# A change to a kernel

A Trainium2 kernel in Tile for eight cores. Each change is traced through the code before it is run; then its result is given, and at the end why.

## The inputs

From the reference program:

~~~python
D_MODEL = 2048
BATCH = 1
SEQ = 512
DEPTH = 1
MIX_WIDTH = D_MODEL
ATTN_WIDTH = MIX_WIDTH // 2
LRU_WIDTH = MIX_WIDTH - ATTN_WIDTH
HEAD_DIM = 128
N_ATTN_HEADS = ATTN_WIDTH // HEAD_DIM
N_LRU_BLOCKS = 8
LRU_BLOCK = LRU_WIDTH // N_LRU_BLOCKS
CONV_WIDTH = 4
LRU_C = 8.0
Q_BLOCK = 128
D_FF = -(-8 * D_MODEL // (3 * 256)) * 256
IN_WIDTH = 3 * ATTN_WIDTH + 2 * LRU_WIDTH
RMS_EPS = 1e-6
kernel_name = "hymba_stickbreak_rglru_swiglu_sandwich"
_drawn_inputs = setup_float32
def setup_float32(seed: int = 0) -> dict:
    key = jax.random.key(0)
    ks = jax.random.split(key, 20)
    f32 = jnp.float32
    def normal(k, shape, fan_in):
        return jax.random.normal(k, shape, f32) * (fan_in ** -0.5)
    def gain(k, shape):
        return 1.0 + 0.02 * jax.random.normal(k, shape, f32)
    def small(k, shape):
        return 0.01 * jax.random.normal(k, shape, f32)
    x = jax.random.normal(ks[0], (BATCH, SEQ, D_MODEL), f32)
    u = jax.random.uniform(ks[10], (DEPTH, LRU_WIDTH), f32, 0.9, 0.999)
    a0 = u ** (1.0 / LRU_C)
    lru_lambda = jnp.log(a0) - jnp.log1p(-a0)
    return {
        "x": x,
        "pre_mix_norm": gain(ks[1], (DEPTH, D_MODEL)),
        "post_mix_norm": gain(ks[2], (DEPTH, D_MODEL)),
        "pre_ffn_norm": gain(ks[3], (DEPTH, D_MODEL)),
        "post_ffn_norm": gain(ks[4], (DEPTH, D_MODEL)),
        "w_in": normal(ks[5], (DEPTH, D_MODEL, IN_WIDTH), D_MODEL),
        "conv_w": normal(ks[6], (DEPTH, CONV_WIDTH, LRU_WIDTH), CONV_WIDTH),
        "conv_b": small(ks[7], (DEPTH, LRU_WIDTH)),
        "w_rgate": normal(ks[8], (DEPTH, N_LRU_BLOCKS, LRU_BLOCK, LRU_BLOCK), LRU_BLOCK),
        "b_rgate": small(ks[9], (DEPTH, LRU_WIDTH)),
        "w_igate": normal(ks[11], (DEPTH, N_LRU_BLOCKS, LRU_BLOCK, LRU_BLOCK), LRU_BLOCK),
        "b_igate": small(ks[12], (DEPTH, LRU_WIDTH)),
        "lru_lambda": lru_lambda,
        "attn_out_norm": gain(ks[13], (DEPTH, ATTN_WIDTH)),
        "lru_out_norm": gain(ks[14], (DEPTH, LRU_WIDTH)),
        "w_out": normal(ks[15], (DEPTH, MIX_WIDTH, D_MODEL), MIX_WIDTH),
        "w_ffn_gate": normal(ks[16], (DEPTH, D_MODEL, D_FF), D_MODEL),
        "w_ffn_up": normal(ks[17], (DEPTH, D_MODEL, D_FF), D_MODEL),
        "w_ffn_down": normal(ks[18], (DEPTH, D_FF, D_MODEL), D_FF),
    }
def setup_float32(seed=0):
    import zlib
    import numpy as np
    out = dict(_drawn_inputs(seed))
    spreads = {}
    factors = {'post_mix_norm': 3.351,
     'pre_ffn_norm': 3.552,
     'post_ffn_norm': 17.421,
     'b_rgate': 26.828,
     'b_igate': 8.0,
     'attn_out_norm': 15.42,
     'lru_out_norm': 16.86}
    for name, (base, spread) in spreads.items():
        noise = np.random.default_rng([zlib.crc32(name.encode()), seed]).standard_normal(out[name].shape)
        drawn = base * np.exp(spread * noise) if base else spread * noise
        out[name] = __import__('jax').numpy.asarray(drawn.astype(out[name].dtype))
    for name, factor in factors.items():
        out[name] = (out[name] * factor).astype(out[name].dtype)
    return out
def setup_inputs():
    return {k: jnp.asarray(v).astype(jnp.bfloat16) for k, v in setup_float32(0).items()}
~~~

## The kernel

This version passes the check below. Parts that the changes do not touch are left out, as marked.

~~~python
import concourse.bass as bass
from concourse import mybir
from contextlib import ExitStack
BF = mybir.dt.bfloat16
F32 = mybir.dt.float32
I32 = mybir.dt.int32
ACT = mybir.ActivationFunctionType
ALU = mybir.AluOpType
AX = mybir.AxisListType.X
ALL = ("core_a", "core_b", "hbm")
GROUPS = [list(range(8))]
EPS = 1e-6
GELU_K = 0.7978845608028654
def input_shard_spec():
    return {
        "w_out": (None, None, ALL),
        "w_ffn_gate": (None, None, ALL),
        "w_ffn_up": (None, None, ALL),
        "w_ffn_down": (None, None, ALL),
        "conv_w": (None, None, ALL),
        "conv_b": (None, ALL),
        "w_rgate": (None, ALL, None, None),
# ... lines 23 to 31 left out
def kernel(tc, ins, outs):
# ... lines 33 to 36 left out
    V = nc.vector
    S = nc.scalar
    PE = nc.tensor
    SP = nc.sync
    def hold(later, earlier, why):
        tc.add_manual_dep(later.ins, earlier.ins.name,
                          mybir.DependencyInfo(mybir.DependencyClass.Sync, mybir.DependencyReason.DATA), reason=why)
    with ExitStack() as top:
        top.enter_context(tc.manual_schedule())
        P = top.enter_context(tc.sbuf_pool(name="perm", bufs=1))
        w_gu = P.tile([128, 16, 1408], BF, name="w_gu")
        XT = [P.tile([128, 8, 516], BF, name=f"XT{h}") for h in range(2)]
        x1m = P.tile([128, 4, 256], BF, name="x1m")
        xcol = P.tile([128, 4, 256], BF, name="xcol")
        Y = [P.tile([128, 8, 520], BF, name=f"Y{h}") for h in range(2)]
        M = [P.tile([128, 8, 524], BF, name=f"M{h}") for h in range(2)]
        mgd = P.tile([128, 4, 256], BF, name="mgd")
        g1bc = P.tile([128, 256], BF, name="g1bc")
        g3bc = P.tile([128, 256], BF, name="g3bc")
        gpre = P.tile([128, 16], F32, name="gpre")
        vec = P.tile([128, 10], F32, name="vec")
        gffn = P.tile([128, 18], F32, name="gffn")
        ident = P.tile([128, 128], BF, name="ident")
        identf = P.tile([128, 128], F32, name="identf")
        onesf = P.tile([128, 128], F32, name="onesf")
        ones1 = P.tile([128, 1], BF, name="ones1")
        onesb = P.tile([128, 128], BF, name="onesb")
        sxx = P.tile([128, 4], F32, name="sxx")
        halfc = P.tile([128, 8], F32, name="halfc")
        epsc = P.tile([128, 1], F32, name="epsc")
        tiny = P.tile([128, 1], F32, name="tiny")
        R1 = P.tile([128, 256], BF, name="R1")
        R2 = [P.tile([128, 256], F32, name=f"R2_{h}") for h in range(2)]
        r1 = [P.tile([128, 2], F32, name=f"r1_{h}") for h in range(2)]
        hmsg = P.tile([128, 5, 256], BF, name="hmsg0")
        hmix = [P.tile([64, 256], BF, name=f"hmix{h}") for h in range(2)]
        PS = top.enter_context(tc.psum_pool(name="ps", bufs=1))
        def acc(name, shape=(128, 256), dt=F32):
            return PS.tile(list(shape), dt, name=name, tag="acc", bufs=5)
        def tpb(name, shape, dt=BF):
            return PS.tile(list(shape), dt, name=name, tag="tp", bufs=3)
        ph1 = ExitStack()
        A = ph1.enter_context(tc.sbuf_pool(name="phaseA", bufs=1))
        w_out_sb = [A.tile([128, 8, 256], BF, name=f"w_out{i}") for i in range(2)]
        wing = {n: A.tile([128, 16, 128], BF, name=f"w_{n}") for n in "xgqkv"}
        gidx = {"q": 0, "k": 1, "v": 2, "x": 3, "g": 4}
        xg = [A.tile([128, 16, 256], BF, name=f"xg{h}") for h in range(2)]
        msgX = [A.tile([128, 516], BF, name=f"msgX{h}") for h in range(2)]
        Rbc = A.tile([128, 512], F32, name="Rbc")
        negones = A.tile([128, 128], BF, name="negones")
        Ltri = A.tile([128, 128], BF, name="Ltri")
        zeros = A.tile([128, 128], BF, name="zeros")
        maskT = A.tile([128, 128], BF, name="maskT")
        rcol = A.tile([128, 4], F32, name="rcol")
        hb = A.tile([128, 2], F32, name="hb")
        la = A.tile([128, 4], F32, name="la")
        c4 = A.tile([128, 2], F32, name="c4")
        dcw = A.tile([128, 4, 128], BF, name="dcw")
        wr = A.tile([128, 128], BF, name="wr")
        wi = A.tile([128, 128], BF, name="wi")
        rowA = A.tile([16, 128], BF, name="rowA")
        rowB = A.tile([10, 128], BF, name="rowB")
        rowC = A.tile([18, 128], BF, name="rowC")
        qT = A.tile([128, 512], BF, name="qT")
        kT = A.tile([128, 512], BF, name="kT")
        vt = A.tile([128, 4, 128], BF, name="vt")
        xl = A.tile([128, 3 + 512], BF, name="xl")
        ph0 = ExitStack()
        cc = ph0.enter_context(tc.collective(replica_groups=GROUPS, shared_outs=[t[:] for t in (*XT, *Y, *M)], sems=6))
        sX, sY, sM = cc.sems[0:2], cc.sems[2:4], cc.sems[4:6]
# ... lines 107 to 109 left out
        S.dma_start(out=rowA[:], in_=ins["pre_mix_norm"][0, :].rearrange("(k p) -> k p", p=128))
        S.dma_start(out=rowB[7:8, :], in_=ins["lru_lambda"][0:1, :])
        S.dma_start(out=rowB[0:4, :], in_=ins["conv_w"][0, :, :])
# ... lines 113 to 134 left out
        T = ph1.enter_context(tc.sbuf_pool(name="temps", bufs=1))
        def load_w(n, after=None):
# ... lines 137 to 140 left out
        def load_wo(i, after=None):
            d = SP.dma_start(out=w_out_sb[i][:], in_=ins["w_out"][0, i * 1024:(i + 1) * 1024, :].rearrange("(k p) f -> p k f", p=128))
            if after is not None:
                hold(d, after, "load behind an exchange")
        pieces = [("w_ffn_gate", 0, 320, 0), ("w_ffn_up", 256, 448, 320), ("w_ffn_up", 0, 256, 512),
                  ("w_ffn_gate", 320, 704, 768), ("w_ffn_up", 448, 704, 1152)]
        def load_gu(p, k0, k1, after=None):
            n, a, b, o = pieces[p]
            d = SP.dma_start(out=w_gu[:, k0:k1, o:o + b - a],
                             in_=ins[n][0, k0 * 128:k1 * 128, a:b].rearrange("(k p) f -> p k f", p=128))
            if after is not None:
                hold(d, after, "load behind an exchange")
# ... lines 153 to 159 left out
        def hs(h):
            return slice(h * 256, (h + 1) * 256)
        def rsqrt_pool(dst, src, n):
            g.tensor_tensor(out=dst, in0=src, in1=halfc[:, 0:n], op=ALU.pow)
        def rows_to_cols(row, n, dst):
            ps = tpb("rows", (128, n))
            PE.transpose(ps[:], row[0:n, :], ident[0:n, 0:n])
            V.tensor_copy(dst[:, 0:n], ps[:])
# ... lines 168 to 182 left out
        def warm(n):
            wp = tpb("warm", (128, 512), F32)
            for _ in range(n):
                PE.matmul(wp[:], onesb[:], onesb[:].unsqueeze(1).to_broadcast([128, 4, 128]), start=True, stop=True)
        xtp = {}
        def x_transpose(h):
            xtp[h] = tpb("xtp", (128, 2, 256))
            for t in range(2):
                for j in range(2):
                    PE.transpose(xtp[h][:, j, t * 128:(t + 1) * 128], xcol[:, 2 * h + t, j * 128:(j + 1) * 128], ident[:])
        def x_send(h):
            d = V.tensor_copy(msgX[h][:, 0:512], xtp[h][:].rearrange("p j f -> p (j f)"))
            cc.remote_dma_broadcast_einops(XT[h][:].bitcast(I32), msgX[h][:].bitcast(I32), remote_sem=sX[h], repeat="R p f -> S p R f")
            return d
        def x_t(h, kt):
            return XT[h][:, kt // 2, (kt % 2) * 256:(kt % 2) * 256 + 256]
        def x_gain(h, k0, k1, every=3):
            for kt in range(k0, k1):
                if kt % every == every - 1:
                    S.activation(out=xg[h][:, kt, :], in_=x_t(h, kt), func=ACT.Copy, scale=gpre[:, kt:kt + 1])
                else:
                    V.tensor_scalar(out=xg[h][:, kt, :], in0=x_t(h, kt), scalar1=gpre[:, kt:kt + 1], scalar2=None, op0=ALU.mult)
        def x_ffn_gain(h, kts, act=False):
            for kt in kts:
                if act:
                    S.activation(out=x_t(h, kt), in_=x_t(h, kt), func=ACT.Copy, scale=gffn[:, kt:kt + 1])
                else:
                    V.tensor_scalar(out=x_t(h, kt), in0=x_t(h, kt), scalar1=gffn[:, kt:kt + 1], scalar2=None, op0=ALU.mult)
        dgx = {}
        def row_scale(h, part):
            c = slice(2 * h, 2 * h + 2)
            if part == 0:
                V.tensor_reduce(out=sxx[:, c], in_=XT[h][:, :, 512:516].bitcast(F32).rearrange("p r f -> p f r"), axis=AX, op=ALU.add)
                S.activation(out=rcol[:, c], in_=sxx[:, c], func=ACT.Ln, scale=1.0 / 2048, bias=epsc[:])
                S.activation(out=rcol[:, c], in_=rcol[:, c], func=ACT.Exp, scale=-0.5)
            elif part == 1:
                dgx[h] = T.tile([128, 2, 128], F32, name="dgx")
                for t in range(2):
                    V.tensor_scalar(out=dgx[h][:, t, :], in0=identf[:], scalar1=rcol[:, 2 * h + t:2 * h + t + 1], scalar2=None, op0=ALU.mult)
            else:
                psr = tpb("psr", (128, 256), F32)
                PE.matmul(psr[:], onesf[:], dgx[h][:].rearrange("p t f -> p (t f)"), start=True, stop=True)
                V.tensor_copy(Rbc[:, hs(h)], psr[:])
        def project(n, h, ps=None, k0=0, k1=16):
            if ps is None:
                ps = acc(f"p{n}{h}")
            for kt in range(k0, k1):
                PE.matmul(ps[:], wing[n][:, kt, :], xg[h][:, kt, :], start=kt == 0, stop=kt == 15)
            return ps
        def evac_x(h, ps):
            V.tensor_tensor(out=xl[:, 3 + h * 256:3 + (h + 1) * 256], in0=ps[:], in1=Rbc[:, hs(h)], op=ALU.mult)
        def evac_q(h, ps):
            V.scalar_tensor_tensor(out=qT[:, hs(h)], in0=ps[:], scalar=128.0 ** -0.5, in1=Rbc[:, hs(h)], op0=ALU.mult, op1=ALU.mult)
        def evac_k(h, ps):
            V.tensor_tensor(out=kT[:, hs(h)], in0=ps[:], in1=Rbc[:, hs(h)], op=ALU.mult)
        def project_v(h):
            ps = acc(f"pv{h}", (128, 2, 128))
            for t in range(2):
                for kt in range(16):
                    PE.matmul(ps[:, t, :], xg[h][:, kt, t * 128:(t + 1) * 128], wing["v"][:, kt, :], start=kt == 0, stop=kt == 15)
            return ps
        def evac_v(h, ps):
            for t in range(2):
                V.tensor_scalar(out=vt[:, 2 * h + t, :], in0=ps[:, t, :], scalar1=rcol[:, 2 * h + t:2 * h + t + 1], scalar2=None, op0=ALU.mult)
        def ltile(name, dt=F32, bufs=1):
            return T.tile([128, 256], dt, name=name, tag=name, bufs=bufs)
        def conv(h):
            ps = acc("conv")
            for k in range(4):
                PE.matmul(ps[:], dcw[:, k, :], xl[:, k + h * 256:k + h * 256 + 256], start=k == 0, stop=k == 3)
            xc = ltile("xc", BF)
            V.tensor_scalar(out=xc[:], in0=ps[:], scalar1=convb, scalar2=None, op0=ALU.add)
            return xc
        def gates_mm(xc):
            gr = acc("gr")
            PE.matmul(gr[:], wr[:], xc[:], start=True, stop=True)
            gi = acc("gi")
            PE.matmul(gi[:], wi[:], xc[:], start=True, stop=True)
            return gr, gi
        def gates_act(gr, gi, xc):
            tr, ti, av, th, a2 = ltile("tr"), ltile("ti"), ltile("av"), ltile("th"), ltile("a2")
            S.activation(out=tr[:], in_=gr[:], func=ACT.Tanh, scale=0.5, bias=hb[:, 0:1])
            S.activation(out=ti[:], in_=gi[:], func=ACT.Tanh, scale=0.5, bias=hb[:, 1:2])
            S.activation(out=a2[:], in_=tr[:], func=ACT.Exp, scale=c4[:, 1:2], bias=c4[:, 1:2])
            S.activation(out=th[:], in_=tr[:], func=ACT.Tanh, scale=c4[:, 0:1], bias=c4[:, 0:1])
            S.activation(out=av[:], in_=tr[:], func=ACT.Exp, scale=c4[:, 0:1], bias=c4[:, 0:1])
            return av, th, ti, a2
        def gates_v(th, ti, a2, xc):
            V.scalar_tensor_tensor(out=th[:], in0=a2[:], scalar=1.0, in1=th[:], op0=ALU.add, op1=ALU.mult)
            V.scalar_tensor_tensor(out=ti[:], in0=ti[:], scalar=1.0, in1=xc[:], op0=ALU.add, op1=ALU.mult)
        def gelu_in(h, ps):
            gl, g3 = ltile("gl"), ltile("g3")
            V.tensor_tensor(out=gl[:], in0=ps[:], in1=Rbc[:, hs(h)], op=ALU.mult)
            S.activation(out=g3[:], in_=gl[:], func=ACT.Square)
            return gl, g3
        def gelu_u(gl, g3):
            V.scalar_tensor_tensor(out=g3[:], in0=g3[:], scalar=1.0 / 0.044715, in1=gl[:], op0=ALU.add, op1=ALU.mult)
            V.tensor_scalar(out=g3[:], in0=g3[:], scalar1=-80.0 / (2 * 0.044715 * GELU_K), scalar2=None, op0=ALU.max)
        def gelu_act(gl, g3):
            S.activation(out=g3[:], in_=g3[:], func=ACT.Exp, scale=-2.0 * 0.044715 * GELU_K)
            S.activation(out=g3[:], in_=g3[:], func=ACT.Ln, bias=1.0)
            S.activation(out=g3[:], in_=g3[:], func=ACT.Exp, scale=-1.0)
            V.tensor_tensor(out=gl[:], in0=g3[:], in1=gl[:], op=ALU.mult)
        hst = {}
        def scan_act(th):
            S.activation(out=th[:], in_=th[:], func=ACT.Ln, scale=-1.0, bias=tiny[:])
            S.activation(out=th[:], in_=th[:], func=ACT.Exp, scale=0.5)
        def scan_v(h, av, th, ti):
            V.scalar_tensor_tensor(out=ti[:], in0=ti[:], scalar=0.5, in1=th[:], op0=ALU.mult, op1=ALU.mult)
            hst[h] = ltile("hst", bufs=2)
            V.tensor_tensor_scan(out=hst[h][:], data0=av[:], data1=ti[:], initial=0.0 if h == 0 else hst[0][:, 255:256],
                                 op0=ALU.mult, op1=ALU.add)
        def lru_out(h, gl):
            yl = ltile("yl", bufs=2)
            V.tensor_tensor(out=yl[:], in0=hst[h][:], in1=gl[:], op=ALU.mult)
            return yl
# ... lines 299 to 302 left out
        NCOL = [[384], [512, 384]]
        def scores(h, b):
            z = tpb(f"z{h}{b}", (128, 512), F32)
            for kb, q0, q1, c0 in lay[h][b]:
                diag = q0 == kb * 128
                PE.matmul(z[:, c0:c0 + q1 - q0], kT[:, kb * 128:(kb + 1) * 128], qT[:, q0:q1], start=True, stop=not diag)
                if diag:
                    PE.matmul(z[:, c0:c0 + 128], ident[:], maskT[:], start=False, stop=True)
            return z
        def softplus(h, b, z, pool):
            n = NCOL[h][b]
            az = pool.tile([128, n], F32, name=f"az{h}{b}")
            S.activation(out=az[:], in_=z[:, 0:n], func=ACT.Abs)
            S.activation(out=az[:], in_=az[:], func=ACT.Exp, scale=-1.0)
            S.activation(out=az[:], in_=az[:], func=ACT.Ln, bias=1.0)
            return az
        def logs(h, b, z, az, pool):
            n = NCOL[h][b]
            sp = pool.tile([128, n], BF, name=f"sp{h}{b}")
            lb = pool.tile([128, n], F32, name=f"lb{h}{b}")
            V.scalar_tensor_tensor(out=sp[:], in0=z[:, 0:n], scalar=0.0, in1=az[:], op0=ALU.max, op1=ALU.add)
            V.scalar_tensor_tensor(out=lb[:], in0=z[:, 0:n], scalar=0.0, in1=az[:], op0=ALU.min, op1=ALU.subtract)
            return sp, lb
        def suffix(h, b, sps):
            s = tpb(f"s{h}{b}", (128, 512), F32)
            flat = [(bb, e) for bb in range(len(lay[h])) for e in lay[h][bb]]
            for kb, q0, q1, c0 in lay[h][b]:
                later = [(bb, e) for bb, e in flat if e[0] > kb]
                PE.matmul(s[:, c0:c0 + q1 - q0], Ltri[:], sps[b][:, c0:c0 + q1 - q0], start=True, stop=not later)
                for j, (bb, (jb, p0, p1, d0)) in enumerate(later):
                    PE.matmul(s[:, c0 + p0 - q0:c0 + q1 - q0], negones[:], sps[bb][:, d0:d0 + p1 - p0],
                              start=False, stop=j == len(later) - 1)
            return s
        def weights(h, b, s, lb, pool):
            n = NCOL[h][b]
            W = pool.tile([128, n], BF, name=f"W{h}{b}")
            V.tensor_tensor(out=lb[:], in0=s[:, 0:n], in1=lb[:], op=ALU.add)
            S.activation(out=W[:], in_=lb[:], func=ACT.Exp)
            return W
        def attn_out(h, Ws):
            yps = acc(f"y{h}")
            flat = [(b, e) for b in range(len(lay[h])) for e in lay[h][b]]
            for i, (b, (kb, q0, q1, c0)) in enumerate(flat):
                PE.matmul(yps[:, q0 - h * 256:q1 - h * 256], vt[:, kb, :], Ws[b][:, c0:c0 + q1 - q0],
                          start=i == 0, stop=i == len(flat) - 1)
            return yps
        msgY = [T.tile([128, 520], BF, name=f"msgY{h}") for h in range(2)]
        msgM = [T.tile([128, 524], BF, name=f"msgM{h}") for h in range(2)]
        sqt = {}
        def lru_msg(h, yl):
            sqt[h] = T.tile([128, 2, 256], BF, name="sq", bufs=2)
            S.activation(out=sqt[h][:, 1, :], in_=yl[:], func=ACT.Square)
            V.tensor_scalar(out=msgY[h][:, 256:512], in0=yl[:], scalar1=glr, scalar2=None, op0=ALU.mult)
        def attn_msg(h, yps):
            S.activation(out=sqt[h][:, 0, :], in_=yps[:], func=ACT.Square)
            V.tensor_scalar(out=msgY[h][:, 0:256], in0=yps[:], scalar1=gat, scalar2=None, op0=ALU.mult)
        def attn_send(h):
            sps = tpb("sps", (128, 4), F32)
            for t in range(2):
                for br in (1, 0):
                    PE.matmul(sps[:, 2 * t + br:2 * t + br + 1], sqt[h][:, br, t * 128:(t + 1) * 128], ones1[:], start=True, stop=True)
            d = V.tensor_copy(msgY[h][:, 512:520].bitcast(F32), sps[:])
            cc.remote_dma_broadcast_einops(Y[h][:].bitcast(I32), msgY[h][:].bitcast(I32), remote_sem=sY[h], repeat="R p f -> S p R f")
            return d
        def branch_rstd(h):
            st = T.tile([128, 4], F32, name="st", bufs=2)
            r = V.tensor_reduce(out=st[:], in_=Y[h][:, :, 512:520].bitcast(F32).rearrange("p r f -> p f r"), axis=AX, op=ALU.add)
            V.tensor_scalar(out=st[:], in0=st[:], scalar1=1.0 / 1024, scalar2=EPS, op0=ALU.mult, op1=ALU.add)
            g.tensor_tensor(out=st[:], in0=st[:], in1=halfc[:, 0:4], op=ALU.pow)
            return st, r
        def mix_mm(h, t):
            mps = acc(f"m{h}{t}", (128, 512))
            for br in (1, 0):
                for r in range(8):
                    PE.matmul(mps[:, br * 256:(br + 1) * 256], Y[h][:, r, br * 256 + t * 128:br * 256 + (t + 1) * 128],
                              w_out_sb[br][:, r, :], start=r == 0, stop=r == 7)
            return mps
        def mix_stats(h, t, mps, st):
            mst = msgM[h][:, 512:524].bitcast(F32)
            ma = ltile("ma", bufs=2)
            S.activation(out=ma[:], in_=mps[:, 0:256], func=ACT.Copy, scale=st[:, 2 * t:2 * t + 1])
            m = ltile("m", bufs=2)
            V.scalar_tensor_tensor(out=m[:], in0=mps[:, 256:512], scalar=st[:, 2 * t + 1:2 * t + 2], in1=ma[:], op0=ALU.mult, op1=ALU.add)
            mg = mgd[:, 2 * h + t, :]
            V.tensor_tensor(out=mg, in0=m[:], in1=g1bc[:], op=ALU.mult)
            j1 = ltile("junk", BF, bufs=3)
            S.activation(out=j1[:], in_=m[:], func=ACT.Square, accum_out=mst[:, t:t + 1])
            j2 = ltile("junk", BF, bufs=3)
            S.activation(out=j2[:], in_=mg, func=ACT.Square, accum_out=mst[:, 4 + t:5 + t])
            j3 = ltile("junk", BF, bufs=3)
            V.scalar_tensor_tensor(out=j3[:], in0=mg, scalar=1.0, in1=xcol[:, 2 * h + t, :], op0=ALU.mult, op1=ALU.mult,
                                   accum_out=mst[:, 2 + t:3 + t])
        def mix_send(h):
            mtp = tpb("mtp", (128, 2, 256))
            for t in range(2):
                for j in range(2):
                    PE.transpose(mtp[:, j, t * 128:(t + 1) * 128], mgd[:, 2 * h + t, j * 128:(j + 1) * 128], ident[:])
            for j in range(2):
                d = V.tensor_scalar(out=msgM[h][:, j * 256:(j + 1) * 256], in0=mtp[:, j, :], scalar1=g2own[:, j:j + 1], scalar2=None, op0=ALU.mult)
            cc.remote_dma_broadcast_einops(M[h][:].bitcast(I32), msgM[h][:].bitcast(I32), remote_sem=sM[h], repeat="R p f -> S p R f")
            return d
        s3t = {}
        def ffn_scale1(h):
            s3 = P.tile([128, 6], F32, name="s3", tag="s3", bufs=2)
            s3t[h] = s3
            first = V.tensor_reduce(out=s3[:], in_=M[h][:, :, 512:524].bitcast(F32).rearrange("p r f -> p f r"), axis=AX, op=ALU.add)
            u = P.tile([128, 4], F32, name="u", tag="u", bufs=2)
            V.tensor_scalar(out=u[:, 0:2], in0=s3[:, 0:2], scalar1=1.0 / 2048, scalar2=EPS, op0=ALU.mult, op1=ALU.add)
            g.tensor_tensor(out=r1[h][:], in0=u[:, 0:2], in1=halfc[:, 0:2], op=ALU.pow)
            return first
        def ffn_scale1b(h):
            dg = P.tile([128, 2, 128], BF, name="dgb", tag="dgb", bufs=1)
            for t in range(2):
                V.tensor_scalar(out=dg[:, t, :], in0=ident[:], scalar1=r1[h][:, t:t + 1], scalar2=None, op0=ALU.mult)
            rps = tpb("rps", (128, 256), F32)
            PE.matmul(rps[:], onesb[:], dg[:].rearrange("p t f -> p (t f)"), start=True, stop=True)
            V.tensor_copy(R1[:], rps[:])
        def bcast_rows(col, dst):
            dg = P.tile([128, 2, 128], F32, name="dg", tag="dg", bufs=1)
            for t in range(2):
                V.tensor_scalar(out=dg[:, t, :], in0=identf[:], scalar1=col[:, t:t + 1], scalar2=None, op0=ALU.mult)
            rps = tpb("rps", (128, 256), F32)
            PE.matmul(rps[:], onesf[:], dg[:].rearrange("p t f -> p (t f)"), start=True, stop=True)
            V.tensor_copy(dst[:], rps[:])
        def combine(h, r, eng):
            mv = M[h][:, r, 0:512].rearrange("p (j f) -> p j f", j=2)
            xv = XT[h][:, r, 0:512].rearrange("p (j f) -> p j f", j=2)
            eng.tensor_tensor(out=mv, in0=mv, in1=R1[:].unsqueeze(1).to_broadcast([128, 2, 256]), op=ALU.mult)
            eng.tensor_tensor(out=mv, in0=mv, in1=xv, op=ALU.add)
        def x1_own(h):
            for t in range(2):
                V.scalar_tensor_tensor(out=x1m[:, 2 * h + t, :], in0=mgd[:, 2 * h + t, :], scalar=r1[h][:, t:t + 1],
                                       in1=xcol[:, 2 * h + t, :], op0=ALU.mult, op1=ALU.add)
        def ffn_scale2(h):
            s3 = s3t[h]
            u = P.tile([128, 4], F32, name="u", tag="u", bufs=2)
            u1 = u[:, 0:2]
            V.tensor_tensor(out=u1, in0=s3[:, 4:6], in1=r1[h][:], op=ALU.mult)
            V.scalar_tensor_tensor(out=u1, in0=s3[:, 2:4], scalar=2.0, in1=u1, op0=ALU.mult, op1=ALU.add)
            V.tensor_tensor(out=u1, in0=u1, in1=r1[h][:], op=ALU.mult)
            V.tensor_tensor(out=u1, in0=u1, in1=sxx[:, 2 * h:2 * h + 2], op=ALU.add)
            V.tensor_scalar(out=u1, in0=u1, scalar1=0.0, scalar2=1.0 / 2048, op0=ALU.max, op1=ALU.mult)
            V.tensor_scalar(out=u1, in0=u1, scalar1=EPS, scalar2=None, op0=ALU.add)
            g.tensor_tensor(out=u[:, 2:4], in0=u1, in1=halfc[:, 0:2], op=ALU.pow)
            return u
        def ffn_scale2b(h, u):
            bcast_rows(u[:, 2:4], R2[h])
        def gcol(i):
            return 128 * i if i < 2 else 768 + 128 * (i - 2)
        def ucol(i):
            return 512 + 128 * i if i < 2 else (320 + 64 if i == 2 else 1152 + 128 * (i - 3))
        MIX = 256
        def gu_group(h, cols, names, k0=0, k1=16, ps=None):
            if ps is None:
                ps = [acc(f"{n}{h}") for n in names]
            for kt in range(k0, k1):
                for p_, c in zip(ps, cols):
                    PE.matmul(p_[:], w_gu[:, kt, c:c + 128], M[h][:, kt // 2, (kt % 2) * 256:(kt % 2) * 256 + 256], start=kt == 0, stop=kt == 15)
            return ps
        def swiglu(h, gp, up, dst, lo=0, n=128):
            gs = P.tile([128, 256], F32, name="gs", tag="gs", bufs=2)
            us = P.tile([128, 256], BF, name="us", tag="us", bufs=2)
            V.tensor_tensor(out=gs[:n, :], in0=gp, in1=R2[h][0:n, :], op=ALU.mult)
            S.activation(out=gs[:n, :], in_=gs[:n, :], func=ACT.Silu)
            V.tensor_tensor(out=us[:n, :], in0=up, in1=R2[h][lo:lo + n, :], op=ALU.mult)
            return g.tensor_tensor(out=dst, in0=gs[:n, :], in1=us[:n, :], op=ALU.mult)
# ... lines 469 to 473 left out
        for n in "qkgv":
            load_w(n, after=sent_x0)
        rows_to_cols(rowA, 16, gpre)
        warm(3)
        rows_to_cols(rowB, 10, vec)
        small_vectors()
        warm(6)
        SP.dma_start(out=rowC[0:16, :], in_=ins["pre_ffn_norm"][0, :].rearrange("(k p) -> k p", p=128))
        SP.dma_start(out=rowC[16:18, :], in_=ins["pre_ffn_norm"][0, bass.ds(pid_s * 256, 256)].rearrange("(k p) -> k p", p=128))
        SP.dma_start(out=g1bc[:], in_=ins["post_mix_norm"][0:1, :].to_broadcast([128, 256]))
        SP.dma_start(out=g3bc[:], in_=ins["post_ffn_norm"][0:1, :].to_broadcast([128, 256]))
        cc.wait_inc(sX[0], 16, acquire=[XT[0][:]])
        row_scale(0, 0)
        x_gain(0, 0, 6)
        row_scale(0, 1)
        x_gain(0, 6, 16)
        S.preload_act_table_set("exp_and_others")
        px = project("x", 0, None, 0, 12)
        row_scale(0, 2)
        project("x", 0, px, 12, 16)
        evac_x(0, px)
        sent_x1 = x_send(1)
        load_wo(1, after=sent_x1)
        pq = project("q", 0, None, 0, 8)
        xc = conv(0)
        project("q", 0, pq, 8, 12)
        gr, gi = gates_mm(xc)
        project("q", 0, pq, 12, 16)
        av, th, ti, a2 = gates_act(gr, gi, xc)
        evac_q(0, pq)
        gates_v(th, ti, a2, xc)
        S.preload_act_table_set("natural_log_exp_and_others")
        pk = project("k", 0)
        evac_k(0, pk)
        z = scores(0, 0)
        pg = project("g", 0)
        az = softplus(0, 0, z, T)
        gl0, g30 = gelu_in(0, pg)
        scan_act(th)
        sp0, lb0 = logs(0, 0, z, az, T)
        s = suffix(0, 0, [sp0])
        gelu_u(gl0, g30)
        pv = project_v(0)
        rows_to_cols(rowC, 18, gffn)
        W0 = weights(0, 0, s, lb0, T)
        gelu_act(gl0, g30)
        scan_v(0, av, th, ti)
        evac_v(0, pv)
        yl0 = lru_out(0, gl0)
        lru_msg(0, yl0)
        yps = attn_out(0, [W0])
        attn_msg(0, yps)
        cc.wait_inc(sX[1], 16, acquire=[XT[1][:]])
        sent_y0 = attn_send(0)
        load_wo(0, after=sent_y0)
        load_gu(0, 0, 8)
        load_gu(1, 0, 8)
        load_gu(2, 0, 8)
        row_scale(1, 0)
        x_gain(1, 0, 6, 2)
        row_scale(1, 1)
        x_gain(1, 6, 16, 2)
        S.preload_act_table_set("exp_and_others")
        x_ffn_gain(0, range(1, 16, 2), act=True)
        px = project("x", 1, None, 0, 12)
        cc.wait_inc(sY[0], 16, acquire=[Y[0][:]])
        st0, first_y = branch_rstd(0)
        row_scale(1, 2)
        project("x", 1, px, 12, 16)
        evac_x(1, px)
        x_ffn_gain(0, range(0, 8, 2))
        mp0 = mix_mm(0, 0)
        mix_stats(0, 0, mp0, st0)
        mp1 = mix_mm(0, 1)
        pq = project("q", 1, None, 0, 8)
        mix_stats(0, 1, mp1, st0)
        xc = conv(1)
        project("q", 1, pq, 8, 12)
        mix_send(0)
        gr, gi = gates_mm(xc)
        project("q", 1, pq, 12, 16)
        av, th, ti, a2 = gates_act(gr, gi, xc)
        S.preload_act_table_set("natural_log_exp_and_others")
        evac_q(1, pq)
        pk = project("k", 1)
        x_ffn_gain(0, range(8, 16, 2))
        evac_k(1, pk)
        gates_v(th, ti, a2, xc)
        pv = project_v(1)
        zb = scores(1, 1)
        za = scores(1, 0)
        evac_v(1, pv)
        pg = project("g", 1)
        azb = softplus(1, 1, zb, T)
        aza = softplus(1, 0, za, T)
        scan_act(th)
        cc.wait_inc(sM[0], 16, acquire=[M[0][:]])
        first_m = ffn_scale1(0)
        ffn_scale1b(0)
        for p in range(3):
            load_gu(p, 8, 16, after=first_m)
        for p in (3, 4):
            for k0 in (0, 8):
                load_gu(p, k0, k0 + 8)
        for r in range(6):
            combine(0, r, V)
            if r in (0, 2):
                combine(0, 6 + r // 2, g)
            if r == 1:
                gl1, g31 = gelu_in(1, pg)
        mixp, gp, up = gu_group(0, (MIX, gcol(0), ucol(0)), ("mix", "g", "u"))
        spb, lbb = logs(1, 1, zb, azb, T)
        spa, lba = logs(1, 0, za, aza, T)
        sb = suffix(1, 1, [spa, spb])
        sa = suffix(1, 0, [spa, spb])
        u = ffn_scale2(0)
        ffn_scale2b(0, u)
        Wb = weights(1, 1, sb, lbb, T)
        Wa = weights(1, 0, sa, lba, T)
        gelu_u(gl1, g31)
        gelu_act(gl1, g31)
        S.preload_act_table_set("silu_and_others")
        swiglu(0, mixp[0:64, :], mixp[64:128, :], hmix[0][:], lo=64, n=64)
        swiglu(0, gp[:], up[:], hmsg[:, 0, :])
        gp, up = gu_group(0, (gcol(1), ucol(1)), ("g", "u"), 0, 8)
        yps = attn_out(1, [Wa, Wb])
        scan_v(1, av, th, ti)
        yl1 = lru_out(1, gl1)
        lru_msg(1, yl1)
        attn_msg(1, yps)
        gu_group(0, (gcol(1), ucol(1)), ("g", "u"), 8, 16, (gp, up))
        attn_send(1)
        swiglu(0, gp[:], up[:], hmsg[:, 1, :])
        gp, up = gu_group(0, (gcol(2), ucol(2)), ("g", "u"))
        swiglu(0, gp[:], up[:], hmsg[:, 2, :])
        cc.wait_inc(sY[1], 16, acquire=[Y[1][:]])
        st1, _ = branch_rstd(1)
        mp0 = mix_mm(1, 0)
        mix_stats(1, 0, mp0, st1)
        mp1 = mix_mm(1, 1)
        mix_stats(1, 1, mp1, st1)
        x_ffn_gain(1, range(1, 16, 2), act=True)
        gp, up = gu_group(0, (gcol(3), ucol(3)), ("g", "u"), 0, 8)
        sent_m1 = mix_send(1)
        x_ffn_gain(1, range(0, 16, 2))
        x1_own(0)
        gu_group(0, (gcol(3), ucol(3)), ("g", "u"), 8, 16, (gp, up))
        swiglu(0, gp[:], up[:], hmsg[:, 3, :])
        gp, up = gu_group(0, (gcol(4), ucol(4)), ("g", "u"))
        swiglu(0, gp[:], up[:], hmsg[:, 4, :])
        cc.wait_inc(sM[1], 16, acquire=[M[1][:]])
        ph0.close()
        ph1.close()
        B = top.enter_context(tc.sbuf_pool(name="ffn", bufs=1, reuse_waits="tile"))
        H = [B.tile([128, 5, 8, 256], BF, name=f"H{h}") for h in range(2)]
        Hm = [B.tile([64, 8, 256], BF, name=f"Hm{h}") for h in range(2)]
        X1 = [B.tile([128, 8, 2, 256], BF, name=f"X1_{h}") for h in range(2)]
        w_d = B.tile([128, 8, 5, 256], BF, name="w_d")
        w_dm = B.tile([64, 8, 256], BF, name="w_dm")
        Ff = [Y[0][:].rearrange("p r f -> p (r f)"), Y[1][:].rearrange("p r f -> p (r f)")]
        F = [Ff[t // 2][:, (t % 2) * 2080:(t % 2) * 2080 + 2064].rearrange("p (r f) -> p r f", r=8) for t in range(4)]
        hmsgs = [hmsg, B.tile([128, 5, 256], BF, name="hmsg1")]
# ... lines 636 to 642 left out
        with tc.collective(replica_groups=GROUPS, shared_outs=[t[:] for t in (*H, *Hm, *X1, *Y)], sems=16) as c2:
            sems = list(c2.sems)
            def send_h(h, tiles):
                s_ = sems.pop()
                for q in tiles:
                    c2.remote_dma_broadcast_einops(H[h][:, q, :, :], hmsgs[h][:, q, :], remote_sem=s_, repeat="R p f -> S p R f")
                return s_, tiles
            def send_mix(h):
                s_ = sems.pop()
                c2.remote_dma_broadcast_einops(Hm[h][:], hmix[h][:], remote_sem=s_, repeat="R p f -> S p R f")
                return s_
            def send_x1(h):
                s_ = sems.pop()
                c2.remote_dma_broadcast_einops(X1[h][:].rearrange("p r t f -> p r (t f)"), x1m[:, 2 * h:2 * h + 2, :].rearrange("p t f -> p (t f)"),
                                               remote_sem=s_, repeat="R p f -> S p R f")
                return s_
            def arrive_h(h, sm, sent):
                c2.wait_inc(sm, 16, acquire=[Hm[h][:]])
                for s_, tiles in sent:
                    c2.wait_inc(s_, 16 * len(tiles), acquire=[H[h][:, tiles[0]:tiles[-1] + 1, :, :]])
            ffn_scale1(1)
            ffn_scale1b(1)
            for r in range(8):
                combine(1, r, V)
                if r == 4:
                    u = ffn_scale2(1)
            sm0 = send_mix(0)
            hs0 = [send_h(0, [0, 1, 2, 3, 4])]
            sx1 = [send_x1(0)]
            hs1 = []
            for i in range(5):
                if i == 0:
                    mixp, gp, up = gu_group(1, (MIX, gcol(0), ucol(0)), ("mix", "g", "u"))
                    ffn_scale2b(1, u)
                    swiglu(1, mixp[0:64, :], mixp[64:128, :], hmix[1][:], lo=64, n=64)
                    sm1 = send_mix(1)
                else:
                    gp, up = gu_group(1, (gcol(i), ucol(i)), ("g", "u"))
                swiglu(1, gp[:], up[:], hmsgs[1][:, i, :])
                hs1.append(send_h(1, [i]))
                if i == 0:
# ... lines 684 to 686 left out
            arrive_h(1, sm1, hs1)
            for h in range(2):
                c2.wait_inc(sx1[h], 16, acquire=[X1[h][:]])
            def down(t):
                h, tt = t // 2, t % 2
                tsl = slice(tt * 128, (tt + 1) * 128)
                dps = acc("dps")
                for r in range(8):
                    PE.matmul(dps[:], Hm[h][:, r, tsl], w_dm[:, r, :], start=r == 0, stop=False)
                for i in range(5):
                    for r in range(8):
                        PE.matmul(dps[:], H[h][:, i, r, tsl], w_d[:, r, i, :], start=False, stop=(i == 4 and r == 7))
                return dps
            def down_send(t, dps):
                fm = B.tile([128, 258], BF, name="fm", bufs=2)
                jf = B.tile([128, 256], BF, name="jf", bufs=2)
                S.activation(out=jf[:], in_=dps[:], func=ACT.Square, accum_out=fm[:, 256:258].bitcast(F32))
                V.tensor_tensor(out=fm[:, 0:256], in0=dps[:], in1=g3bc[:], op=ALU.mult)
                sF = sems.pop()
                c2.remote_dma_broadcast_einops(F[t].bitcast(I32), fm[:].bitcast(I32), remote_sem=sF, repeat="R p f -> S p R f")
                c2.wait_inc(sF, 16, acquire=[F[t]])
            def finish_rows(t):
                h, tt = t // 2, t % 2
                fs = B.tile([128, 2], F32, name="fs", bufs=2)
                V.tensor_reduce(out=fs[:, 0:1], in_=F[t][:, :, 256:258].bitcast(F32).rearrange("p r f -> p f r"), axis=AX, op=ALU.add)
                V.tensor_scalar(out=fs[:, 0:1], in0=fs[:, 0:1], scalar1=1.0 / 2048, scalar2=EPS, op0=ALU.mult, op1=ALU.add)
                rsqrt_pool(fs[:, 1:2], fs[:, 0:1], 1)
                ov = out[0, t * 128:(t + 1) * 128, :].rearrange("p (r f) -> p r f", r=8)
                for q in range(2):
                    rs = slice(4 * q, 4 * q + 4)
                    V.scalar_tensor_tensor(out=X1[h][:, rs, tt, :], in0=F[t][:, rs, 0:256], scalar=fs[:, 1:2], in1=X1[h][:, rs, tt, :], op0=ALU.mult, op1=ALU.add)
                    SP.dma_start(out=ov[:, rs, :], in_=X1[h][:, rs, tt, :])
            for t in range(4):
                dps = down(t)
                if t > 0:
                    finish_rows(t - 1)
                down_send(t, dps)
            finish_rows(3)
~~~

## The check

Each version is built for the chip and then run in the instruction-level simulator with its race detector on. The run must end, and the outputs must be finite and agree with the reference within bounds. A version can fail by a data race, a semaphore race, a deadlock, NaN or inf, wrong values, a read of memory that it has not written, or a refusal by the build. The simulator fills memory that was never written with NaN and refuses most reads of bytes that still belong to an earlier tile. Tile gives a tile its slot at its first write; tiles of one tag take their slots in the order in which the code first writes them, while other ready work may be reordered; a deadlock over slots is found when the kernel is built. The race detector takes semaphore waits and drains, with what follows from them, as order. Queue order serves between TensorE's matmuls and transposes, except in the row-tile case below; on another engine it does not order a compute instruction's write after an earlier compute instruction's read, whatever the distance. It also counts as data races, when nothing orders them, two engines on one PSUM bank and 32-partition quadrant, reads included; two matmuls from different row tiles of one tiling mode into one bank and quadrant; and two Pool instructions in which different Q7 cores both read or both write the same 16 partitions, the cores being counted from each operand's start partition. A wait on an engine's compute instruction covers its earlier compute instructions. Most reads of SBUF or PSUM bytes last written under another tensor's name are refused, padding included.

## Change 1, to the kernel above

~~~diff
--- before.py
+++ after.py
@@ -196,10 +196,13 @@
             return d
         def x_t(h, kt):
             return XT[h][:, kt // 2, (kt % 2) * 256:(kt % 2) * 256 + 256]
-        def x_gain(h, k0, k1, every=3):
-            for kt in range(k0, k1):
-                if kt % every == every - 1:
+        def x_gain(h, kts, eng):
+            for kt in kts:
+                if eng == "act":
                     S.activation(out=xg[h][:, kt, :], in_=x_t(h, kt), func=ACT.Copy, scale=gpre[:, kt:kt + 1])
+                elif eng == "pool":
+                    g.tensor_tensor(out=xg[h][:, kt:kt + 2, :], in0=XT[h][:, kt // 2, 0:512].rearrange("p (j f) -> p j f", j=2),
+                                    in1=gpre[:, kt:kt + 2].unsqueeze(2).to_broadcast([128, 2, 256]), op=ALU.mult)
                 else:
                     V.tensor_scalar(out=xg[h][:, kt, :], in0=x_t(h, kt), scalar1=gpre[:, kt:kt + 1], scalar2=None, op0=ALU.mult)
         def x_ffn_gain(h, kts, act=False):
@@ -223,11 +226,12 @@
                 psr = tpb("psr", (128, 256), F32)
                 PE.matmul(psr[:], onesf[:], dgx[h][:].rearrange("p t f -> p (t f)"), start=True, stop=True)
                 V.tensor_copy(Rbc[:, hs(h)], psr[:])
-        def project(n, h, ps=None, k0=0, k1=16):
+        def project(n, h, ps=None, k0=0, k1=16, order=tuple(range(16))):
             if ps is None:
                 ps = acc(f"p{n}{h}")
-            for kt in range(k0, k1):
-                PE.matmul(ps[:], wing[n][:, kt, :], xg[h][:, kt, :], start=kt == 0, stop=kt == 15)
+            for i in range(k0, k1):
+                kt = order[i]
+                PE.matmul(ps[:], wing[n][:, kt, :], xg[h][:, kt, :], start=i == 0, stop=i == 15)
             return ps
         def evac_x(h, ps):
             V.tensor_tensor(out=xl[:, 3 + h * 256:3 + (h + 1) * 256], in0=ps[:], in1=Rbc[:, hs(h)], op=ALU.mult)
@@ -316,11 +320,13 @@
             S.activation(out=az[:], in_=az[:], func=ACT.Exp, scale=-1.0)
             S.activation(out=az[:], in_=az[:], func=ACT.Ln, bias=1.0)
             return az
-        def logs(h, b, z, az, pool):
+        def logs(h, b, z, az, pool, mid=None):
             n = NCOL[h][b]
             sp = pool.tile([128, n], BF, name=f"sp{h}{b}")
             lb = pool.tile([128, n], F32, name=f"lb{h}{b}")
             V.scalar_tensor_tensor(out=sp[:], in0=z[:, 0:n], scalar=0.0, in1=az[:], op0=ALU.max, op1=ALU.add)
+            if mid is not None:
+                mid()
             V.scalar_tensor_tensor(out=lb[:], in0=z[:, 0:n], scalar=0.0, in1=az[:], op0=ALU.min, op1=ALU.subtract)
             return sp, lb
         def suffix(h, b, sps):
@@ -436,14 +442,15 @@
         def ffn_scale2(h):
             s3 = s3t[h]
             u = P.tile([128, 4], F32, name="u", tag="u", bufs=2)
-            u1 = u[:, 0:2]
-            V.tensor_tensor(out=u1, in0=s3[:, 4:6], in1=r1[h][:], op=ALU.mult)
-            V.scalar_tensor_tensor(out=u1, in0=s3[:, 2:4], scalar=2.0, in1=u1, op0=ALU.mult, op1=ALU.add)
-            V.tensor_tensor(out=u1, in0=u1, in1=r1[h][:], op=ALU.mult)
-            V.tensor_tensor(out=u1, in0=u1, in1=sxx[:, 2 * h:2 * h + 2], op=ALU.add)
-            V.tensor_scalar(out=u1, in0=u1, scalar1=0.0, scalar2=1.0 / 2048, op0=ALU.max, op1=ALU.mult)
-            V.tensor_scalar(out=u1, in0=u1, scalar1=EPS, scalar2=None, op0=ALU.add)
-            g.tensor_tensor(out=u[:, 2:4], in0=u1, in1=halfc[:, 0:2], op=ALU.pow)
+            u1, u2 = u[:, 0:2], u[:, 2:4]
+            g.tensor_tensor(out=u1, in0=s3[:, 4:6], in1=r1[h][:], op=ALU.mult)
+            g.tensor_tensor(out=u1, in0=u1, in1=s3[:, 2:4], op=ALU.add)
+            g.tensor_tensor(out=u1, in0=u1, in1=s3[:, 2:4], op=ALU.add)
+            g.tensor_tensor(out=u1, in0=u1, in1=r1[h][:], op=ALU.mult)
+            g.tensor_tensor(out=u1, in0=u1, in1=sxx[:, 2 * h:2 * h + 2], op=ALU.add)
+            g.tensor_scalar(out=u1, in0=u1, scalar1=0.0, scalar2=1.0 / 2048, op0=ALU.max, op1=ALU.mult)
+            g.tensor_scalar(out=u1, in0=u1, scalar1=EPS, scalar2=None, op0=ALU.add)
+            g.tensor_tensor(out=u2, in0=u1, in1=halfc[:, 0:2], op=ALU.pow)
             return u
         def ffn_scale2b(h, u):
             bcast_rows(u[:, 2:4], R2[h])
@@ -484,9 +491,10 @@
         SP.dma_start(out=g3bc[:], in_=ins["post_ffn_norm"][0:1, :].to_broadcast([128, 256]))
         cc.wait_inc(sX[0], 16, acquire=[XT[0][:]])
         row_scale(0, 0)
-        x_gain(0, 0, 6)
+        x_gain(0, (0, 1, 3, 4), "dve")
+        x_gain(0, (2, 5, 8, 11, 14), "act")
         row_scale(0, 1)
-        x_gain(0, 6, 16)
+        x_gain(0, (6, 7, 9, 10, 12, 13, 15), "dve")
         S.preload_act_table_set("exp_and_others")
         px = project("x", 0, None, 0, 12)
         row_scale(0, 2)
@@ -505,71 +513,74 @@
         S.preload_act_table_set("natural_log_exp_and_others")
         pk = project("k", 0)
         evac_k(0, pk)
+        gl_in = {}
         z = scores(0, 0)
         pg = project("g", 0)
         az = softplus(0, 0, z, T)
-        gl0, g30 = gelu_in(0, pg)
         scan_act(th)
-        sp0, lb0 = logs(0, 0, z, az, T)
+        sp0, lb0 = logs(0, 0, z, az, T, mid=lambda: gl_in.update(v=gelu_in(0, pg)))
+        gl0, g30 = gl_in["v"]
         s = suffix(0, 0, [sp0])
+        pv = project_v(0)
+        W0 = weights(0, 0, s, lb0, T)
         gelu_u(gl0, g30)
-        pv = project_v(0)
-        rows_to_cols(rowC, 18, gffn)
-        W0 = weights(0, 0, s, lb0, T)
         gelu_act(gl0, g30)
         scan_v(0, av, th, ti)
         evac_v(0, pv)
+        cc.wait_inc(sX[1], 16, acquire=[XT[1][:]])
+        x_gain(1, (8, 10, 12, 14), "pool")
+        x_gain(1, (0, 1, 2, 3), "act")
+        yps = attn_out(0, [W0])
         yl0 = lru_out(0, gl0)
         lru_msg(0, yl0)
-        yps = attn_out(0, [W0])
         attn_msg(0, yps)
-        cc.wait_inc(sX[1], 16, acquire=[XT[1][:]])
+        px = project("x", 1, None, 0, 4)
         sent_y0 = attn_send(0)
         load_wo(0, after=sent_y0)
         load_gu(0, 0, 8)
         load_gu(1, 0, 8)
         load_gu(2, 0, 8)
         row_scale(1, 0)
-        x_gain(1, 0, 6, 2)
+        x_gain(1, (4, 5, 6, 7), "dve")
         row_scale(1, 1)
-        x_gain(1, 6, 16, 2)
         S.preload_act_table_set("exp_and_others")
-        x_ffn_gain(0, range(1, 16, 2), act=True)
-        px = project("x", 1, None, 0, 12)
+        project("x", 1, px, 4, 12)
         cc.wait_inc(sY[0], 16, acquire=[Y[0][:]])
         st0, first_y = branch_rstd(0)
         row_scale(1, 2)
         project("x", 1, px, 12, 16)
         evac_x(1, px)
-        x_ffn_gain(0, range(0, 8, 2))
+        rows_to_cols(rowC, 18, gffn)
+        x_ffn_gain(0, range(0, 6))
         mp0 = mix_mm(0, 0)
         mix_stats(0, 0, mp0, st0)
         mp1 = mix_mm(0, 1)
-        pq = project("q", 1, None, 0, 8)
+        pq = project("q", 1)
         mix_stats(0, 1, mp1, st0)
+        mix_send(0)
         xc = conv(1)
-        project("q", 1, pq, 8, 12)
-        mix_send(0)
+        pk = project("k", 1, None, 0, 8)
+        evac_q(1, pq)
         gr, gi = gates_mm(xc)
-        project("q", 1, pq, 12, 16)
+        project("k", 1, pk, 8, 16)
         av, th, ti, a2 = gates_act(gr, gi, xc)
         S.preload_act_table_set("natural_log_exp_and_others")
-        evac_q(1, pq)
-        pk = project("k", 1)
-        x_ffn_gain(0, range(8, 16, 2))
+        x_ffn_gain(0, range(6, 13))
         evac_k(1, pk)
         gates_v(th, ti, a2, xc)
+        x_ffn_gain(0, range(13, 16), act=True)
         pv = project_v(1)
         zb = scores(1, 1)
         za = scores(1, 0)
         evac_v(1, pv)
-        pg = project("g", 1)
         azb = softplus(1, 1, zb, T)
         aza = softplus(1, 0, za, T)
         scan_act(th)
+        pg = project("g", 1, None, 0, 8)
         cc.wait_inc(sM[0], 16, acquire=[M[0][:]])
         first_m = ffn_scale1(0)
         ffn_scale1b(0)
+        project("g", 1, pg, 8, 16)
         for p in range(3):
             load_gu(p, 8, 16, after=first_m)
         for p in (3, 4):
@@ -581,26 +592,26 @@
                 combine(0, 6 + r // 2, g)
             if r == 1:
                 gl1, g31 = gelu_in(1, pg)
-        mixp, gp, up = gu_group(0, (MIX, gcol(0), ucol(0)), ("mix", "g", "u"))
+        mixp, gp0, up0 = gu_group(0, (MIX, gcol(0), ucol(0)), ("mix", "g", "u"))
         spb, lbb = logs(1, 1, zb, azb, T)
         spa, lba = logs(1, 0, za, aza, T)
         sb = suffix(1, 1, [spa, spb])
         sa = suffix(1, 0, [spa, spb])
         u = ffn_scale2(0)
-        ffn_scale2b(0, u)
         Wb = weights(1, 1, sb, lbb, T)
         Wa = weights(1, 0, sa, lba, T)
         gelu_u(gl1, g31)
         gelu_act(gl1, g31)
         S.preload_act_table_set("silu_and_others")
-        swiglu(0, mixp[0:64, :], mixp[64:128, :], hmix[0][:], lo=64, n=64)
-        swiglu(0, gp[:], up[:], hmsg[:, 0, :])
         gp, up = gu_group(0, (gcol(1), ucol(1)), ("g", "u"), 0, 8)
+        ffn_scale2b(0, u)
         yps = attn_out(1, [Wa, Wb])
         scan_v(1, av, th, ti)
         yl1 = lru_out(1, gl1)
         lru_msg(1, yl1)
         attn_msg(1, yps)
+        swiglu(0, mixp[0:64, :], mixp[64:128, :], hmix[0][:], lo=64, n=64)
+        swiglu(0, gp0[:], up0[:], hmsg[:, 0, :])
         gu_group(0, (gcol(1), ucol(1)), ("g", "u"), 8, 16, (gp, up))
         attn_send(1)
         swiglu(0, gp[:], up[:], hmsg[:, 1, :])
@@ -619,9 +630,16 @@
         x1_own(0)
         gu_group(0, (gcol(3), ucol(3)), ("g", "u"), 8, 16, (gp, up))
         swiglu(0, gp[:], up[:], hmsg[:, 3, :])
-        gp, up = gu_group(0, (gcol(4), ucol(4)), ("g", "u"))
-        swiglu(0, gp[:], up[:], hmsg[:, 4, :])
+        gp, up = gu_group(0, (gcol(4), ucol(4)), ("g", "u"), 0, 12)
         cc.wait_inc(sM[1], 16, acquire=[M[1][:]])
+        ffn_scale1(1)
+        ffn_scale1b(1)
+        gu_group(0, (gcol(4), ucol(4)), ("g", "u"), 12, 16, (gp, up))
+        for r in range(8):
+            combine(1, r, V)
+            if r == 1:
+                swiglu(0, gp[:], up[:], hmsg[:, 4, :])
+                u = ffn_scale2(1)
         ph0.close()
         ph1.close()
         B = top.enter_context(tc.sbuf_pool(name="ffn", bufs=1, reuse_waits="tile"))
@@ -660,12 +678,6 @@
                 c2.wait_inc(sm, 16, acquire=[Hm[h][:]])
                 for s_, tiles in sent:
                     c2.wait_inc(s_, 16 * len(tiles), acquire=[H[h][:, tiles[0]:tiles[-1] + 1, :, :]])
-            ffn_scale1(1)
-            ffn_scale1b(1)
-            for r in range(8):
-                combine(1, r, V)
-                if r == 4:
-                    u = ffn_scale2(1)
             sm0 = send_mix(0)
             hs0 = [send_h(0, [0, 1, 2, 3, 4])]
             sx1 = [send_x1(0)]
@@ -687,15 +699,15 @@
             arrive_h(1, sm1, hs1)
             for h in range(2):
                 c2.wait_inc(sx1[h], 16, acquire=[X1[h][:]])
-            def down(t):
+            def down(t, c0=0, c1=256):
                 h, tt = t // 2, t % 2
                 tsl = slice(tt * 128, (tt + 1) * 128)
-                dps = acc("dps")
+                dps = acc("dps", (128, c1 - c0))
                 for r in range(8):
-                    PE.matmul(dps[:], Hm[h][:, r, tsl], w_dm[:, r, :], start=r == 0, stop=False)
+                    PE.matmul(dps[:], Hm[h][:, r, tsl], w_dm[:, r, c0:c1], start=r == 0, stop=False)
                 for i in range(5):
                     for r in range(8):
-                        PE.matmul(dps[:], H[h][:, i, r, tsl], w_d[:, r, i, :], start=False, stop=(i == 4 and r == 7))
+                        PE.matmul(dps[:], H[h][:, i, r, tsl], w_d[:, r, i, c0:c1], start=False, stop=(i == 4 and r == 7))
                 return dps
             def down_send(t, dps):
                 fm = B.tile([128, 258], BF, name="fm", bufs=2)
@@ -709,13 +721,19 @@
                 h, tt = t // 2, t % 2
                 fs = B.tile([128, 2], F32, name="fs", bufs=2)
                 V.tensor_reduce(out=fs[:, 0:1], in_=F[t][:, :, 256:258].bitcast(F32).rearrange("p r f -> p f r"), axis=AX, op=ALU.add)
-                V.tensor_scalar(out=fs[:, 0:1], in0=fs[:, 0:1], scalar1=1.0 / 2048, scalar2=EPS, op0=ALU.mult, op1=ALU.add)
-                rsqrt_pool(fs[:, 1:2], fs[:, 0:1], 1)
+                S.activation(out=fs[:, 1:2], in_=fs[:, 0:1], func=ACT.Ln, scale=1.0 / 2048, bias=epsc[:])
+                S.activation(out=fs[:, 1:2], in_=fs[:, 1:2], func=ACT.Exp, scale=-0.5)
                 ov = out[0, t * 128:(t + 1) * 128, :].rearrange("p (r f) -> p r f", r=8)
+                fr = M[t % 2][:, :, 0:256]
                 for q in range(2):
                     rs = slice(4 * q, 4 * q + 4)
-                    V.scalar_tensor_tensor(out=X1[h][:, rs, tt, :], in0=F[t][:, rs, 0:256], scalar=fs[:, 1:2], in1=X1[h][:, rs, tt, :], op0=ALU.mult, op1=ALU.add)
+                    if q == 0:
+                        V.tensor_scalar(out=fr[:, rs, :], in0=F[t][:, rs, 0:256], scalar1=fs[:, 1:2], scalar2=None, op0=ALU.mult)
+                    else:
+                        S.activation(out=fr[:, rs, :], in_=F[t][:, rs, 0:256], func=ACT.Copy, scale=fs[:, 1:2])
+                    V.tensor_tensor(out=X1[h][:, rs, tt, :], in0=fr[:, rs, :], in1=X1[h][:, rs, tt, :], op=ALU.add)
                     SP.dma_start(out=ov[:, rs, :], in_=X1[h][:, rs, tt, :])
+            S.preload_act_table_set("natural_log_exp_and_others")
             for t in range(4):
                 dps = down(t)
                 if t > 0:
~~~

### Trace

1. The hunks, in order.
- `x_gain` now takes a kt list and an engine. The pool form writes two kt slices of `xg[h]` per instruction. `project` gains `order`.
- `logs` gains `mid`. `ffn_scale2` moves to Pool and uses tag `u`.
- Prologue: the `x_gain(0, ...)` calls are split.
- Middle: `gelu_in(0)` runs inside `logs`, the wait on `sX[1]` comes earlier, `rows_to_cols(rowC)` comes later, `px` for half 1 is split into 4/8/4, `mix_send(0)` moves, `pk` and `pg` are split, and the `x_ffn_gain(0, ...)` ranges change.
- FFN half 0: the first groups are named `gp0, up0`. `ffn_scale2b` and the two first `swiglu` calls move later, past `attn_out(1, ...)`. Tags `acc` and `tp`.
- Tail: `ffn_scale1(1)`, `ffn_scale1b(1)` and `combine(1, ...)` run before `ph0.close()`.
- `down` gets column bounds. `finish_rows` uses ScalarE and the `M` buffers.

2. Does `x_gain` cover all 16 slices? Half 0: dve 0,1,3,4 and 6,7,9,10,12,13,15; act 2,5,8,11,14. That is 16 with no repeat. Half 1: pool 8,10,12,14, each writing kt and kt+1, gives 8 to 15; act 0 to 3; dve 4 to 7. Again 16. `project("x", 1, None, 0, 4)` reads only slices 0 to 3, which the act call wrote earlier in the code; slices 4 to 7 are written before `project("x", 1, px, 4, 12)`. The default `order` leaves `start` at i = 0 and `stop` at i = 15.

3. Is the pool operand legal? `XT[h][:, kt // 2, 0:512]` viewed as (2, 256) matches `xg[h][:, kt:kt + 2, :]`, and kt is always even. `gpre[:, kt:kt + 2].unsqueeze(2)` broadcasts to the same shape. All three are SBUF operands, and Pool is barred from PSUM. The acquire `cc.wait_inc(sX[1], 16, acquire=[XT[1][:]])` stands just above.

4. Is `gffn` written before its first read, now that `rows_to_cols(rowC, 18, gffn)` moved? The first reader is `x_ffn_gain(0, range(0, 6))`, the next line. The old earlier call `x_ffn_gain(0, range(1, 16, 2), act=True)` was removed. `mix_send(0)` with `g2own` comes later still; the binding of `g2own` is left out. Ranges 0-5, 6-12 and 13-15 cover each kt once, before `combine(0, ...)`.

5. `logs` with `mid`: the lambda runs `gelu_in(0, pg)` between the two `V.scalar_tensor_tensor` calls, and `gl_in["v"]` is read after `logs` returns. `logs` calls the lambda before it returns, so the new name is bound. The Pool chain in `ffn_scale2` computes s3[4:6]·r1 + 2·s3[2:4] by two adds, which is the same value. Its operands are SBUF and keep the same partitions.

6. The `acc` tag has `bufs=5`. Numbering tiles by first write in the new code: px0 1, pq0 2, conv 3, gr 4, gi 5, pk0 6, pg0 7, pv0 8, y0 9, px1 10, m00 11, m01 12, pq1 13, conv1 14, pk1 15, gr1 16, gi1 17, pv1 18, pg1 19. Tile 6 needs px0 read: `evac_x(0, px)` is earlier. Tile 15 needs px1 read: `evac_x(1, px)` is earlier. Tile 17 needs m01: `mix_stats(0, 1, mp1, st0)` is earlier. Tile 18 needs conv1 or pq1 read: `conv(1)` and `evac_q(1, pq)` are earlier. Up to here every reuse finds its reader above it.

7. Continuing: mixp 20, gp0 21, up0 22 come from `gu_group(0, (MIX, gcol(0), ucol(0)), ...)`. They take the places of pk1, gr1 and gi1, which `evac_k` and `gates_act` have read. Next `gp, up = gu_group(0, (gcol(1), ucol(1)), ("g", "u"), 0, 8)` gives 23 and 24, in place of pv1 (`evac_v`) and pg1 (`gelu_in(1, pg)` in the combine loop). All five slots now hold mixp, gp0, up0, gp, up.

8. Then `yps = attn_out(1, [Wa, Wb])` first writes tile 25. Is any of the five released by then? mixp is read only by `swiglu(0, mixp[0:64, :], mixp[64:128, :], ...)`, and gp0/up0 only by `swiglu(0, gp0[:], up0[:], ...)`. The diff moved both below `attn_msg(1, yps)`. gp/up still await `gu_group(..., 8, 16, (gp, up))`, also below. So five tiles are live and a sixth is asked for. Before the change both swiglu calls stood above, freeing three slots.

9. Can the slot come free some other way? The whole kernel is inside `tc.manual_schedule()`, whose name points to engine queues in code order. On VectorE the order is then `attn_msg`'s `V.tensor_scalar(out=msgY[h][:, 0:256], in0=yps[:], ...)`, then the swiglu's `V.tensor_tensor(out=gs[:n, :], in0=gp, ...)`. ScalarE likewise has `attn_msg`'s Square of `yps` ahead of the Silu. The page on PSUM in the Trainium skill says the VectorE and ScalarE queues are strict FIFO. So the first matmul of `attn_out` waits for mixp's release, the release waits for the swiglu on VectorE, that stands behind `attn_msg`, and `attn_msg` waits for `attn_out`. The cycle closes.

10. Would free reordering save it? The swiglu on mixp needs only mixp and `R2[0]`, and `ffn_scale2b(0, u)` comes before `attn_out`. A reordering scheduler could therefore issue it early. With a manual schedule that freedom is not indicated; this is the one doubt.

11. The `tp` tag, bufs 3: mtp, zb, za are followed by rps from `ffn_scale1b`, which needs mtp read, and `mix_send(0)` reads it earlier. Then sb, sa and the next rps take the slots of the earlier rps, zb and za, the last two read by the two `logs` calls above. The earlier rps is copied by `V.tensor_copy(R1[:], rps[:])`. No cycle there.

12. Tail. `ffn_scale1(1)` follows `cc.wait_inc(sM[1], ...)`, and `x_ffn_gain(1, ...)` precedes `combine(1, r, V)`. Tag `u`, bufs 2: its third and fourth tiles follow the reads of the first and second. `R1` is rewritten after the combines of half 0.

13. `finish_rows` writes `M[t % 2][:, :, 0:256]` after the `gu_group` matmuls that read M, and reads only what it has just written. Ln with `bias=epsc[:]` and scale 1/2048, then Exp at -0.5, gives the same rstd. `down` keeps its default 256 columns.

14. Weighing: the rest closes on the printed lines. The sixth live `acc` tile at `attn_out(1, [Wa, Wb])` makes a circular wait on every code-order schedule, before any value is compared. The forecast is a slot deadlock found at the build.

Verdict before the run: it deadlocks (chance of passing: 8 in 100).

### Result

The version deadlocked.

~~~text
concourse.bass_interp.DeadlockException: Deadlock detected!
Tile y1_894 (needed by I-895, InstMatmult from kernel.py::352) is waiting for a slot of tag 'acc' of pool 'ps' (bufs=5); all of that tag's slots are held by g0_778, g0_870, mix0_777, u0_779, u0_871.
If the tiles on a line above must be live at the same time, raise bufs= for their tag or give some of them another tag.
Core 0, ins I-896, InstMatmult from kernel.py::352 deadlocked waiting for instruction I-895, InstMatmult from kernel.py::352 to start in instruction I-896
Core 0, ins I-897, InstMatmult from kernel.py::352 deadlocked waiting for instruction I-896, InstMatmult from kernel.py::352 to start in instruction I-897
Core 0, ins I-907, InstActivation from kernel.py::363 deadlocked waiting for instruction I-897, InstMatmult from kernel.py::352 to complete in instruction I-907
Core 0, ins I-907, InstActivation from kernel.py::363 deadlocked waiting for instruction I-898, InstMatmult from kernel.py::352 to complete in instruction I-907
Core 0, ins I-908, InstTensorScalarPtr from kernel.py::364 deadlocked waiting for instruction I-907, InstActivation from kernel.py::363 to complete in instruction I-908
Core 0, ins I-908, InstTensorScalarPtr from kernel.py::364 deadlocked waiting for instruction I-898, InstMatmult from kernel.py::352 to complete in instruction I-908
Core 0, ins I-911, InstTensorTensor from kernel.py::472 deadlocked waiting for instruction I-908, InstTensorScalarPtr from kernel.py::364 to start in instruction I-911
Core 0, ins I-912, InstActivation from kernel.py::473 deadlocked waiting for instruction I-911, InstTensorTensor from kernel.py::472 to complete in instruction I-912
Core 0, ins I-912, InstActivation from kernel.py::473 deadlocked waiting for instruction I-907
~~~

## Trying a fix

Steps 8 and 9 found it: y1_894 waits while mix0_777, g0_778, u0_779, g0_870 and u0_871 hold all five `acc` slots, and I-911 waits behind `attn_msg`'s I-908. One slot must come free before `attn_out(1, ...)`; the mix swiglu alone releases one, so the other stays late.

~~~diff
--- before.py
+++ after.py
@@ -606,4 +606,5 @@
         gp, up = gu_group(0, (gcol(1), ucol(1)), ("g", "u"), 0, 8)
         ffn_scale2b(0, u)
+        swiglu(0, mixp[0:64, :], mixp[64:128, :], hmix[0][:], lo=64, n=64)
         yps = attn_out(1, [Wa, Wb])
         scan_v(1, av, th, ti)
@@ -611,5 +612,4 @@
         lru_msg(1, yl1)
         attn_msg(1, yps)
-        swiglu(0, mixp[0:64, :], mixp[64:128, :], hmix[0][:], lo=64, n=64)
         swiglu(0, gp0[:], up0[:], hmsg[:, 0, :])
         gu_group(0, (gcol(1), ucol(1)), ("g", "u"), 8, 16, (gp, up))
~~~

Both reads of `mixp` now need only its matmuls and `R2[0]`, which `ffn_scale2b(0, u)` supplies just above, so four `acc` tiles stay live and `yps` is the fifth. The next pair follows the readers of `gp0`, `up0` and `yps`. No tile or byte is added. The remaining risk is a second fault that the build stop hid: the tail moved before `ph0.close()`, the `M` scratch in `finish_rows`, or a race on the new Pool work. These read clean, so passing is likelier than not. Chance of passing: 77 in 100.

The patched version passed the check.

The run confirms that one released slot is enough and that nothing behind the build stop fails the check, though the patched version was not run on a chip. The patch cures the fault. It gives up a part of the change: the mix swiglu stands ahead of half 1's attention output again, and that output's first matmul waits for its reads of `mixp`. The other moved lines passed only together.

## Why change 1 failed

The rule, from the code and the message: in issue order, no more tiles of one tag may be live at a write than the tag has slots, unless a read that frees one can run without the new tile. Before the change both swiglu calls stood above the second gate and up pair and `attn_out(1, [Wa, Wb])`. Three of the five slots therefore had readers ahead of the new tile's reader on VectorE's queue.

On a chip. The build stops while the instructions are being ordered, so no program exists and nothing reaches a chip.

The trace in hindsight. The forecast was right, by the real cause. Steps 7 to 9 decided it, and the patched version, which moves one of the freeing reads back above the new tile, bears them out.

Step 10's doubt, that reordering might issue the swiglu early, is settled by the message, in which the first swiglu multiply waits for the `V.tensor_scalar` of `attn_msg`. Step 9's reading of `tc.manual_schedule()` from its name was a guess that the message bears out. Step 4 left the binding of `g2own` open as unprinted. Step 1 was wrong in one point that the forecast did not use: only the two `swiglu` calls moved past `attn_out(1, ...)`, while `ffn_scale2b(0, u)` moved later but still stands above it, as step 10 says.

To carry over. When a change moves the readers of pool tiles below the first write of another tile of the same tag, count the live tiles at that write against `bufs`, and check whether every freeing read must wait for the new tile, as it does when its queue holds it behind a reader of that tile.
